# A change to a kernel

A Trainium2 kernel in Tile for eight cores. Each change is traced through the code before it is run; then its result is given, and at the end why.

## The inputs

From the reference program:

~~~python
D_MODEL = 1024
BATCH = 1
SEQ = 2048
DEPTH = 1
SSM_WIDTH = 512
SSM_GROUP = 16
SSM_GROUPS = SSM_WIDTH // SSM_GROUP
SSM_STATE = 64
ATT_HEADS = 8
ATT_HEAD_DIM = 64
ATT_WIDTH = ATT_HEADS * ATT_HEAD_DIM
KV_LATENT = 128
IDX_HEADS = 4
IDX_HEAD_DIM = 64
TOPK_MAX = 256
Q_BLOCK = 128
FFN_HIDDEN = ((-(-8 * D_MODEL // 3) + 255) // 256) * 256
IN_SIZES = (SSM_WIDTH, ATT_WIDTH, KV_LATENT, IDX_HEADS * IDX_HEAD_DIM, IDX_HEAD_DIM, IDX_HEADS, D_MODEL, D_MODEL)
D_IN = sum(IN_SIZES)
EPS = 1e-6
kernel_name = "hybrid_s5_dsa_swiglu_adaln"
~~~

The reference program's inputs, by name, type and shape, before any split over the cores:

~~~text
x: bfloat16 [1, 2048, 1024]
c: bfloat16 [1, 1024]
w_mod: bfloat16 [1, 1024, 6144]
b_mod: bfloat16 [1, 6144]
norm1_g: bfloat16 [1, 1024]
w_in: bfloat16 [1, 1024, 3524]
ssm_a_re: bfloat16 [1, 32, 64]
ssm_a_im: bfloat16 [1, 32, 64]
ssm_log_dt: bfloat16 [1, 32]
ssm_b_re: bfloat16 [1, 32, 64, 16]
ssm_b_im: bfloat16 [1, 32, 64, 16]
ssm_c_re: bfloat16 [1, 32, 16, 64]
ssm_c_im: bfloat16 [1, 32, 16, 64]
ssm_d: bfloat16 [1, 512]
w_ssm_glu: bfloat16 [1, 512, 2048]
b_ssm_glu: bfloat16 [1, 2048]
kv_norm_g: bfloat16 [1, 128]
idx_k_norm_g: bfloat16 [1, 64]
w_uk: bfloat16 [1, 128, 8, 64]
w_uv: bfloat16 [1, 128, 8, 64]
w_attn_proj: bfloat16 [1, 512, 1024]
w_out: bfloat16 [1, 1024, 1024]
norm2_g: bfloat16 [1, 1024]
w_ffn_gate: bfloat16 [1, 1024, 2816]
w_ffn_up: bfloat16 [1, 1024, 2816]
w_ffn_down: bfloat16 [1, 2816, 1024]
final_g: bfloat16 [1024]
~~~

## The kernel

This version passes the check below. Parts that the changes do not touch are left out, as marked.

~~~python
import math
import numpy as np
import concourse.bass as bass
from concourse import mybir
from concourse.replica_groups import PhysicalAddress, get_dma_mask_from_physical, logical_to_physical_core_id
F32 = mybir.dt.float32
BF16 = mybir.dt.bfloat16
F16 = mybir.dt.float16
ACT = mybir.ActivationFunctionType
OP = mybir.AluOpType
AX = mybir.AxisListType
CORES = ("core_a", "core_b", "hbm")
GROUPS = [list(range(8))]
# ... lines 14 to 17 left out
D, HID, TOPK = 1024, 2816, 256
C_XS, C_Q, C_IX, C_GA = 0, 512, 1024, 1476
N_IX = 452
SPAN = 2.0 ** 13
ACC = 2.0 ** -14
DELTA = SPAN * 2.0 ** -31
QS = 256.0
NEG_S = -3.0 * SPAN
# ... lines 26 to 37 left out
def kernel(tc, ins, outs):
    nc = tc.nc
    out = outs[0]
    vec, act, pool, pe, sp = nc.vector, nc.scalar, nc.gpsimd, nc.tensor, nc.sync
    import contextlib
    st = contextlib.ExitStack()
    with st:
        cst = st.enter_context(tc.sbuf_pool(name="cst", bufs=1))
# ... lines 46 to 53 left out
            return phase.enter_context(tc.sbuf_pool(name=name, bufs=1, reuse_waits="tile"))
        er = newpool("er")
        ps = st.enter_context(tc.psum_pool(name="ps", bufs=4))
        pl = st.enter_context(tc.psum_pool(name="pl", bufs=2))
        def T(shape, dt, name, p=cst, **kw):
            return p.tile(list(shape), dt, name=name, **kw)
        def mmps(name="mm"):
            return ps.tile([128, 512], F32, name=name, tag="mm")
        def allgather(dst, src, stream=None):
            with tc.collective(replica_groups=GROUPS, shared_outs=[dst], sems=1, stream=stream) as cc:
                (r,) = cc.sems
                n = len(src.shape) - 1
                f = " ".join("abcd"[:n])
                inc = cc.remote_dma_broadcast_einops(dst, src, remote_sem=r, repeat=f"R p {f} -> S p R {f}")
                cc.wait_inc(r, inc, acquire=[dst])
        def alltoall(dst, src, stream=None):
            with tc.collective(replica_groups=GROUPS, shared_outs=[dst], sems=1, stream=stream) as cc:
                (r,) = cc.sems
                inc = cc.remote_dma_broadcast_einops(
                    dst, src, remote_sem=r, rearrange="R (S c) f -> S (R c) f", sizes={"S": 8, "R": 8})
                cc.wait_inc(r, inc, acquire=[dst])
        ET = mybir.EngineType
        start = contextlib.ExitStack()
        start.enter_context(tc.manual_schedule(engines={ET.PE, ET.Activation, ET.DVE, ET.Pool, ET.SP}))
        crw = T([8, 128], BF16, "crw")
        sp.dma_start(crw[:], ins["c"][0].rearrange("(k p) -> k p", p=128))
        pid = sp.partition_id()
        lvals = nc.inline_tensor(np.repeat(np.arange(8, dtype=np.float32)[:, None], 128, 1).reshape(8, 128, 1))
        lval = T([128, 1], F32, "lval")
        sp.dma_start(lval[:], lvals[bass.ds(pid, 1)].rearrange("o p f -> (o p) f"))
        wmod = T([128, 8, 768], BF16, "wmod", er, tag="w0")
        wmv = ins["w_mod"][0].rearrange("(k p) n -> p k n", p=128)
        sp.dma_start(wmod[:, 0:4], wmv[:, 0:4])
        act.dma_start(wmod[:, 4:8], wmv[:, 4:8])
        x_sb = T([128, 2, D], BF16, "x_sb", big)
        xv = ins["x"][0].rearrange("(t j l) d -> l j t d", l=8, j=128)
        sp.dma_start(x_sb[:], xv[bass.ds(pid, 1)].rearrange("o j t d -> (o j) t d"))
        def wview(name, c0=None, c1=None):
            v = ins[name][0]
            if c0 is not None:
                v = v[:, c0:c1]
            return v.rearrange("(k p) n -> p k n", p=128)
        wix = T([128, 8, N_IX], BF16, "wix", er)
        idf = T([128, 128], F32, "idf")
        pool.memset(idf[:], 0.0)
        pool.affine_select(out=idf[:], in_=idf[:], compare_op=OP.not_equal, fill=1.0, base=0,
                           pattern=[[-1, 128]], channel_multiplier=1)
        mhalf = T([128, 8], F32, "mhalf")
        pool.memset(mhalf[:], -0.5)
        ddB = T([128, 8, 256], F32, "ddB", er)
        pool.iota(ddB[:], pattern=[[1, 8], [8, 256]], base=-1024, channel_multiplier=-8,
                  allow_small_or_imprecise_dtypes=True)
        rows = T([46, 128], BF16, "rows")
        pool.dma_start(rows[24:30, :], ins["b_mod"][0].rearrange("(k p) -> k p", p=128))
        pool.dma_start(rows[8:16, :], ins["norm1_g"][0].rearrange("(k p) -> k p", p=128))
        pool.dma_start(rows[16:24, :], ins["norm2_g"][0].rearrange("(k p) -> k p", p=128))
        pool.dma_start(rows[30:46, :], ins["b_ssm_glu"][0].rearrange("(k p) -> k p", p=128))
        pool.dma_start(rows[0:8, :], ins["final_g"].rearrange("(k p) -> k p", p=128))
        def bcast(ap_1d, n, name):
            t = T([128, n], BF16, name)
            pool.dma_start(t[:], ap_1d.unsqueeze(0).broadcast_to([128, n]))
# ... lines 115 to 120 stand in the diff
            v = ins[name][0].rearrange("(g s) " + pat + " -> s g " + pat, s=8)
            return v[bass.ds(pid, 1)].rearrange("o g " + pat + " -> (o g) " + pat)
        rws = T([12, 128], BF16, "rws")
        crow = T([64, 2, 2, 64], BF16, "crow")
        br = T([128, 4, 16], BF16, "br")
        bi = T([128, 4, 16], BF16, "bi")
        ldt = T([128, 4], BF16, "ldt")
        ldv = ins["ssm_log_dt"][0].rearrange("(g s) -> s g", s=8)[bass.ds(pid, 1)]
        sp.dma_start(ldt[:], ldv.broadcast_to([128, 4]))
        dre = mine("ssm_a_re", "p").unsqueeze(1).broadcast_to([4, 2, 64])
        dim_ = mine("ssm_a_im", "p").unsqueeze(1).broadcast_to([4, 2, 64])
        sp.dma_start(rws[0:4, :].rearrange("g (h p) -> g h p", h=2), dre)
        sp.dma_start(rws[4:8, :].rearrange("g (h p) -> g h p", h=2), dim_)
        dv = ins["ssm_d"][0].rearrange("(g s c) -> s g c", s=8, c=16)[bass.ds(pid, 1)].rearrange("o g c -> (o g) c")
        sp.dma_start(rws[8:12, :].rearrange("g (l c) -> g l c", l=8), dv.unsqueeze(1).broadcast_to([4, 8, 16]))
        for h in range(2):
            for bt, nm in ((br, "ssm_b_re"), (bi, "ssm_b_im")):
                sp.dma_start(bt[64 * h:64 * h + 64], mine(nm, "p c").rearrange("g p c -> p g c"))
        for i, nm in enumerate(("ssm_c_re", "ssm_c_im")):
            for g in range(4):
                sp.dma_start(crow[16 * g:16 * g + 16, i, 0, :], mine(nm, "c p")[g])
        idb = T([128, 128], BF16, "idb")
        vec.tensor_copy(idb[:], idf[:])
        ones_f = T([128, 128], F32, "ones_f")
        vec.memset(ones_f[:], 1.0)
        idh = T([128, 128], F16, "idh")
        vec.tensor_copy(idh[:], idf[:])
        ones_h = T([128, 128], F16, "ones_h")
        vec.memset(ones_h[:], 1.0)
        def rsqrt_pool(dst, src, w):
            pool.tensor_tensor(out=dst, in0=src, in1=mhalf[:, 0:w], op=OP.pow)
        tp = ps.tile([128, 512], BF16, name="tp", tag="mm")
        pe.transpose(tp[:, 0:8], crw[:, :], idb[0:8, 0:8])
        condf = T([128, 8], F32, "condf")
        act.activation(condf[:], tp[:, 0:8], ACT.Silu)
        cond2 = T([128, 8, 2], BF16, "cond2")
        vec.tensor_copy(cond2[:, :, 0], condf[:])
        vec.tensor_tensor(out=cond2[:, :, 1], in0=condf[:], in1=cond2[:, :, 0], op=OP.subtract)
        accA = T([128, 8, 128], F32, "accA", big)
        accB = T([128, 8, 256], F32, "accB", big, tag="accB")
        lvA = T([128, 1], F32, "lvA")
        vec.tensor_scalar(lvA[:], lval[:], -1024.0, None, op0=OP.add)
        ddd = T([128, 8, 128], F32, "ddd", er)
        dd2 = T([128, 8, 256], F32, "dd2", er)
        act.activation(dd2[:], ddB[:], ACT.Copy, scale=-DELTA * ACC)
        for acc, n, lv in ((accA, 128, lvA), (accB, 256, lval)):
            vec.tensor_scalar(acc[:], ddB[:, :, 0:n], lv[:, 0:1], NEG_S * ACC, op0=OP.is_gt, op1=OP.mult)
            if n == 128:
                vec.tensor_scalar(ddd[:], ddB[:, :, 0:n], 1024.0, -DELTA * ACC, op0=OP.add, op1=OP.mult)
                vec.tensor_tensor(out=acc[:], in0=acc[:], in1=ddd[:], op=OP.add)
        pms = []
        for kh in range(2):
            pm = pl.tile([128, 1024], F32, name="pm", tag="pb")
            for i in range(6):
                for k in range(4 * kh, 4 * kh + 4):
                    pe.matmul(pm[:, 2 * i:2 * i + 2], lhsT=wmod[:, k, 128 * i:128 * i + 128], rhs=cond2[:, k, :],
                              start=(k % 4 == 0), stop=(k % 4 == 3))
            pms.append(pm[:, 0:12].rearrange("p (i t) -> p i t", t=2))
        tp2 = ps.tile([128, 512], BF16, name="tp2", tag="mm")
        pe.transpose(tp2[:, 0:46], rows[:, :], idb[0:46, 0:46])
        mod6 = T([128, 6], F32, "mod6")
        m6 = T([128, 2, 6, 2], F32, "m6")
        vec.tensor_copy(m6[:, 0], pms[0])
        pvec = T([128, 46], F32, "pvec")
        vec.tensor_copy(pvec[:], tp2[:, 0:46])
        fg = pvec[:, 0:8]
        vec.tensor_tensor(out=m6[:, 1], in0=m6[:, 0], in1=pms[1], op=OP.add)
        vec.tensor_tensor(out=mod6[:], in0=m6[:, 1, :, 0], in1=pvec[:, 24:30], op=OP.add)
        vec.tensor_tensor(out=mod6[:], in0=mod6[:], in1=m6[:, 1, :, 1], op=OP.add)
        mod = T([128, 8, 6], F32, "mod")
        allgather(mod[:], mod6[:])
        actc = T([128, 3], F32, "actc")
        vec.memset(actc[:, 2:3], -MAGIC)
        vec.memset(actc[:, 0:1], 0.25)
        vec.memset(actc[:, 1:2], MAGIC)
        cuts = (2.0 * TOPK - 1024 - 1.5, TOPK - 0.5)
        edges = (-7.5 * DELTA, 2048.5 * DELTA)
        nedge = T([128, 2], F32, "nedge")
        cut4, edge4 = T([128, 4], F32, "cut4"), T([128, 4], F32, "edge4")
        for e in range(2):
            vec.memset(edge4[:, 2 * e:2 * e + 2], edges[e])
            for t in range(2):
# ... lines 203 to 227 stand in the diff
        xn = T([128, 2, D], F32, "xn", er)
        for t in range(2):
            act.activation(sq[t][:], x_sb[:, t, :], ACT.Square, accum_out=ssv[:, t:t + 1])
            vec.tensor_scalar(ssv[:, t:t + 1], ssv[:, t:t + 1], 1.0 / D, EPS, op0=OP.mult, op1=OP.add)
            rsqrt_pool(rs1[:, t:t + 1], ssv[:, t:t + 1], 1)
# ... lines 233 to 242 stand in the diff
        shift1, scale1, gate1 = modf[:, 0:8], modf[:, 8:16], modf[:, 16:24]
# ... lines 244 to 249 stand in the diff
        ul = T([128, 8, 256], BF16, "ul", er)
        pts_ = [pl.tile([128, 1024], F32, name="pix", tag="pb") for _ in range(2)]
        trs = {}
        def xtrans(t):
            for k in range(8):
                if t == 0 and k % 2 == 0:
                    tx = mmps("tx")
                    trs[k], trs[k + 1] = tx[:, 0:256], tx[:, 256:512]
                pe.transpose(trs[k][:, 128 * t:128 * t + 128], xn[:, t, 128 * k:128 * k + 128], idf[:])
        def proj(k):
            for t in range(2):
                for i, u in enumerate((uh, ul)):
                    pe.matmul(pts_[t][:, 0:N_IX], lhsT=u[:, k, 128 * t:128 * t + 128], rhs=wix[:, k, :],
                              start=(k == 0 and i == 0), stop=(k == 7 and i == 1))
        svec = T([128, 12], F32, "svec")
        svt = pts_[1][:, 512:524]
        xtrans(0)
        pe.matmul(svt, lhsT=rws[:, :], rhs=idb[0:12, 0:12], start=True, stop=True)
        xtrans(1)
        act.copy(svec[:], svt)
        trg = pt_("trg", (128, 4, 4, NP))
        are, aim = svec[:, 0:4], svec[:, 4:8]
        ar = pt_("ar", p=er)
        ptt(ar[:], are, dtv[:], OP.mult)
        tau = pt_("tau", p=er)
        ptt(tau[:], aim, dtv[:], OP.mult)
        pts(tau[:], tau[:], 1.0 / TWO_PI, None, OP.mult)
        rnd = pt_("rnd", p=er)
        pts(rnd[:], tau[:], MAGIC, MAGIC, OP.add, OP.subtract)
        ptt(tau[:], tau[:], rnd[:], OP.subtract)
        t8 = pt_("t8")
        pts(t8[:], tau[:], 8.0, None, OP.mult)
        pts(rnd[:], t8[:], MAGIC, MAGIC, OP.add, OP.subtract)
        ptt(t8[:], t8[:], rnd[:], OP.subtract)
        ang = pt_("ang", (128, 4, 4, NP), p=er)
        mg = pt_("mg", (128, 2, 4, NP))
        def outer(o, v, w):
            ptt(o, v.unsqueeze(1).broadcast_to([128, 4, NP]), w.unsqueeze(2).broadcast_to([128, 4, NP]), OP.mult)
        outer(ang[:, 0], nir[:], tau[:])
        outer(ang[:, 2], ni9[:], tau[:])
        for kd in (0, 2):
            pts(ang[:, kd], ang[:, kd], phi[:, kd // 2:kd // 2 + 1], None, OP.add)
        outer(mg[:, 0], nir[:], ar[:])
        outer(mg[:, 1], ni9[:], ar[:])
        for kd in (0, 2):
            pool.tensor_copy(ang[:, kd + 1], ang[:, kd])
            pts(ang[:, kd], ang[:, kd], 0.25, None, OP.add)
        angf = ang[:].rearrange("p a g n -> p (a g n)")
        rnd2 = pt_("rnd2", (128, 16 * NP), p=er)
        pts(rnd2[:], angf, MAGIC, MAGIC, OP.add, OP.subtract)
        ptt(angf, angf, rnd2[:], OP.subtract)
        lb = pt_("lb", (128, 2, 4))
        lba = pt_("lba", (128, 2, 4), p=er)
        pts(lba[:, 1], tau[:], 0.0, None, OP.add)
        pts(lba[:, 0], tau[:], 0.25, None, OP.add)
        lbr = pt_("lbr", (128, 2, 4), p=er)
        pts(lbr[:], lba[:], MAGIC, MAGIC, OP.add, OP.subtract)
        ptt(lba[:], lba[:], lbr[:], OP.subtract)
        pool.tensor_copy(crow[:, :, 1, :], crow[:, :, 0, :])
        for k in range(8):
            ut = T([128, 256], F32, "ut", wk, tag="w", bufs=11)
            act.activation(ut[:], trs[k], ACT.Identity, scale=a1[:, k:k + 1], bias=shift1[:, k:k + 1])
            vec.tensor_copy(uh[:, k, :], ut[:])
            vec.tensor_tensor(out=ul[:, k, :], in0=ut[:], in1=uh[:, k, :], op=OP.subtract)
            proj(k)
            if k == 3:
                wxs = wtile("wxs", [128, 8, 512], wview("w_in", C_XS, C_XS + 512), uh[:, 3, 0:1])
                wq = wtile("wq", [128, 8, 512], wview("w_in", C_Q, C_Q + 512), uh[:, 3, 0:1])
                wuk = T([128, 512], BF16, "wuk", big)
                sp.dma_start(wuk[:], ins["w_uk"][0].rearrange("c h d -> c (h d)"))
                wuv = T([128, 512], BF16, "wuv", big)
                sp.dma_start(wuv[:], ins["w_uv"][0].rearrange("c h d -> c (h d)"))
        act.activation(mg[:], mg[:], ACT.Exp)
        act.activation(trg[:].rearrange("p a g n -> p (a g n)"), angf, ACT.Sin, scale=TWO_PI)
        act.activation(lb[:], lba[:], ACT.Sin, scale=TWO_PI)
        vec.tensor_tensor(out=accB[:], in0=accB[:], in1=dd2[:], op=OP.add)
        xst = T([128, 4, 256], BF16, "xst", big, tag="xst")
        pxs = []
        def xs_proj(gp, g2):
            if g2 == 0:
                pxs.append(mmps("px"))
            g = 2 * gp + g2
            for k in range(8):
                pe.matmul(pxs[gp][:, 256 * g2:256 * g2 + 256], lhsT=wxs[:, k, 128 * g:128 * g + 128], rhs=uh[:, k, :], start=(k == 0), stop=(k == 7))
        def xs_copy(gp):
            act.copy(xst[:, 2 * gp:2 * gp + 2, :].rearrange("p a b -> p (a b)"), pxs[gp][:])
        xs_proj(0, 0)
        xs_proj(0, 1)
        kts = T([128, 256], F16, "kts", er)
        kvs = T([128, 512], F16, "kvs", er)
        stk, stc = T([128, 2], F32, "stk"), T([128, 2], F32, "stc")
        rk_, rc_ = T([128, 2], F32, "rk_"), T([128, 2], F32, "rc_")
        jq = T([128, 192], BF16, "jq")
        s8 = T([128, 2, 4], F32, "s8")
        r8 = T([128, 2, 4], F32, "r8")
        for t in range(2):
# ... lines 346 to 365 stand in the diff
        for t in range(2):
            act.activation(jq[:, 0:128], pts_[t][:, 0:128], ACT.Square, scale=128.0 ** -0.5, accum_out=stc[:, t:t + 1])
        KT = T([128, 8, 256], F16, "KT", big, tag="KT")
        allgather(KT[:], kts[:])
        inv_norm(1)
        vec.tensor_scalar(stc[:], stc[:], EPS, None, op0=OP.add)
        rsqrt_pool(rc_[:], stc[:], 2)
        xs_proj(1, 0)
        qhl = T([128, 2, 4, 256], F16, "qhl", big, tag="qhl")
        qhT, qlT = qhl[:, 0], qhl[:, 1]
        qls = []
        def q_ops(t):
            qn = T([128, 4, 64], F32, "qn", sml)
            qh = T([128, 4, 2, 64], F16, "qh", sml)
            qnb = qn[:].unsqueeze(2).broadcast_to([128, 4, 2, 64])
            qlo = T([128, 4, 2, 64], F16, "qlo", sml)
            qls.append(qlo)
            def tr(src, dst):
                th = ps.tile([128, 512], F16, name="thq", tag="mm")
                for h in range(4):
                    pe.transpose(th[:, 128 * h:128 * h + 128], src[:, h].rearrange("p a b -> p (a b)"), idh[:])
                return lambda: act.copy(dst[:, :, 128 * t:128 * t + 128], th[:].rearrange("p (h q) -> p h q", h=4))
# ... lines 388 to 394 stand in the diff
        wa = T([128, 2, 4], F32, "wa", sml)
        wsum = T([128, 2], F32, "wsum", sml)
        wn = T([128, 2, 4], F32, "wn", sml)
        lo = T([128, 2], F32, "lo", sml)
        qa[0]()
        qa[1]()
        qa[3]()()
        qa[2]()
        vec.tensor_tensor(out=wa[:], in0=s8[:], in1=r8[:], op=OP.mult)
        qb[0]()
        for t in range(2):
            vec.tensor_tensor(out=wa[:, t, :], in0=wa[:, t, :], in1=pts_[t][:, 448:452], op=OP.mult)
# ... lines 407 to 413 stand in the diff
        act.copy(kvs[:, 0:256], cth[:, 0:256])
        kv = T([128, 8, 512], F16, "kv", big)
# ... lines 416 to 422 stand in the diff
        vec.tensor_scalar(wsum[:], wsum[:], 1e-30, None, op0=OP.add)
        vec.reciprocal(wsum[:], wsum[:])
# ... lines 425 to 436 stand in the diff
        pw2 = T([128, NIT + 1], F32, "pw2")
        sp.dma_start(pw2[:], ptab[:, :])
        idx9 = T([128, 9], F32, "idx9")
        pool.iota(idx9[:], pattern=[[2, 9]], base=0, channel_multiplier=0, allow_small_or_imprecise_dtypes=True)
# ... lines 441 to 464 stand in the diff
                pi = mmps("pi") if step % 2 == 0 else pl.tile([128, 1024], F32, name="pi", tag="pb")[:, 0:512]
                kr = KT[:, r0:r0 + rs_, 0:n]
                pv = pi if step % 2 else pi[:]
                pe.matmul(pv, lhsT=qhT[:, h, 128 * t:128 * t + 128], rhs=kr, start=True, stop=False)
                pe.matmul(pv, lhsT=qlT[:, h, 128 * t:128 * t + 128], rhs=kr, start=False, stop=True)
# ... lines 470 to 476 stand in the diff
            tcp = ps.tile([128, 512], BF16, name="tcp", tag="mm")
            pe.transpose(tcp[:, 0:64], crow[:, i].rearrange("p a b -> p (a b)"), idb[0:64, 0:64])
            act.copy(crt[:, i].rearrange("p g c -> p (g c)"), tcp[:, 0:64])
            act.mul(crn[:, i].rearrange("p g c -> p (g c)"), tcp[:, 0:64], -1.0)
        score(0, 0, 2)
        qb_copies = [qb[3](), qb[4]()]
        score(0, 2, 4)
# ... lines 484 to 490 stand in the diff
        score(1, 6, 7)
# ... lines 492 to 501 stand in the diff
        def tiny(name, w=1):
            return T([128, w], F32, name, sml, tag=name, bufs=2)
        def countA(neg_thr, c, jk=jkA):
            act.activation(jk[:], accs[0], ACT.Sign, scale=1.0 / ACC, bias=neg_thr, accum_out=c)
        cs2 = T([128, 2, 2], F32, "cs2", sml)
        for e in range(2):
            countA(nedge[:, e:e + 1], cs2[:, e, 0:1])
        act.activation(lng[:, 0], lng[:, 1], ACT.Identity, bias=actc[:, 0:1])
        lnrs = {}
        for hf in (0, 1):
# ... lines 512 to 528 stand in the diff
        cim = pt_("cim", p=md)
        ptt(cre[:], lm1[:], are, OP.mult)
        ptt(tq[:], lb[:, 1], aim, OP.mult)
        ptt(cre[:], cre[:], tq[:], OP.add)
        ptt(cre[:], cre[:], den[:], OP.mult)
        ptt(cim[:], lb[:, 1], are, OP.mult)
        ptt(tq[:], lm1[:], aim, OP.mult)
        ptt(cim[:], cim[:], tq[:], OP.subtract)
        ptt(cim[:], cim[:], den[:], OP.mult)
        def bc16(a):
            return a.unsqueeze(2).broadcast_to([128, 4, 16])
        bbr = pt_("bbr", (128, 4, 16), p=md)
        bbi = pt_("bbi", (128, 4, 16), p=md)
        tb = pt_("tb", (128, 4, 16), p=md)
        ptt(bbr[:], br[:], bc16(cre[:]), OP.mult)
        ptt(tb[:], bi[:], bc16(cim[:]), OP.mult)
        ptt(bbr[:], bbr[:], tb[:], OP.subtract)
        ptt(bbi[:], bi[:], bc16(cre[:]), OP.mult)
        ptt(tb[:], br[:], bc16(cim[:]), OP.mult)
        ptt(bbi[:], bbi[:], tb[:], OP.add)
        WET = T([128, 4, 8, 16], BF16, "WET", md)
        WSWT = T([128, 4, 8, 16], BF16, "WSWT", md)
        WY = T([128, 4, 9, 16], BF16, "WY", md)
        WY2 = T([128, 4, 9, 16], BF16, "WY2", md)
        def pair(dst, n, terms, op):
            os_ = []
            for q, (kd, coef) in enumerate(terms):
                o = T([128, 4, 9, 16], F32, f"pr{q}", md, tag=f"pr{q}")
                ptt(o[:, :, 0:n, :], coef.unsqueeze(2).broadcast_to([128, 4, n, 16]),
                    trg[:, kd, :, 0:n].unsqueeze(3).broadcast_to([128, 4, n, 16]), OP.mult)
                os_.append(o[:, :, 0:n, :])
            ptt(dst[:], os_[0], os_[1], op)
        pair(WET, 8, ((0, bbr[:]), (1, bbi[:])), OP.subtract)
        X = T([128, 4, 256], BF16, "X", big, tag="X")
        alltoall(X[:].rearrange("p g j -> p (g j)"), xst[:].rearrange("p g j -> p (g j)"))
        pair(WSWT, 8, ((1, bbr[:]), (0, bbi[:])), OP.add)
        for hf in (0, 1):
            ptt(lng[:, hf], lng[:, hf], lnrs[hf][:], OP.subtract)
        pair(WY, 9, ((2, crt[:, 0]), (3, crt[:, 1])), OP.subtract)
        def f_cst():
            act.activation(cst_t[:], lng[:], ACT.Sin, scale=TWO_PI)
        CTt, STt = cst_t[:, 0], cst_t[:, 1]
        wide = T([128, 2048], F32, "wide", md)
        w16 = wide[:].bitcast(F16)
        y16, j16 = w16[:, 0:2048], w16[:, 2048:4096]
        def countB(thr, c):
            vec.tensor_scalar(j16, y16, thr, None, op0=OP.is_ge, op1=OP.add, accum_out=c)
        wukT = T([128, 4, 128], BF16, "wukT", md)
        qT = T([128, 4, 256], F16, "qT", md, tag="zc")
        qlat = T([128, 8, 256], F16, "qlat", big)
        qlv = qlat[:].rearrange("p (a b) j -> p a b j", b=2)
        def f_wuk():
            tw = ps.tile([128, 512], BF16, name="tw", tag="mm")
            for hp in range(4):
                pe.transpose(tw[:, 128 * hp:128 * hp + 128], wuk[:, 128 * hp:128 * hp + 128], idb[:])
            act.copy(wukT[:].rearrange("p a b -> p (a b)"), tw[:])
        def f_q(gp):
            pq = mmps("pq")
            for g2 in range(2):
                hp = 2 * gp + g2
                for k in range(8):
                    pe.matmul(pq[:, 256 * g2:256 * g2 + 256], lhsT=wq[:, k, 128 * hp:128 * hp + 128], rhs=uh[:, k, :],
# ... lines 591 to 602 left out
        def f_gmm(i):
            pgs[i] = pg = pl.tile([128, 1024], F32, name="pg", tag="pb")
            for f in range(4):
                for k in range(8):
                    pe.matmul(pg[:, 256 * f:256 * f + 256], lhsT=wg[i][:, k, 128 * f:128 * f + 128], rhs=uh[:, k, :],
# ... lines 608 to 613 left out
        def f_row():
            tpm = ps.tile([128, 512], BF16, name="tpm", tag="mm")
            pe.transpose(tpm[0:24, 0:128], m24[:], idb[:])
# ... lines 617 to 619 left out
            sp.dma_start(gbc[:], scr.unsqueeze(0).broadcast_to([128, 3, D]))
        wes = {}
        def f_we(src, nm):
            dst = T([128, 4, 128], BF16, nm, md, tag="wsw" if nm == "WSW" else nm)
# ... lines 624 to 629 left out
        WT = T([128, 4, 128], BF16, "WT", md)
        def f_toep():
            fpad = T([128, 4, 240], BF16, "fpad", md)
            ypad = T([128, 4, 256], BF16, "ypad", md)
# ... lines 634 to 637 left out
            ss["dgd"] = dgd = T([128, 4, 128], BF16, "dgd", md, tag="dgd")
            for g in range(4):
                pts(dgd[:, g, :], idf[:], svec[:, 8 + g:9 + g], None, OP.mult)
# ... lines 641 to 651 left out
        def f_ep(gp):
            if gp == 0:
                ss["Ep"] = T([128, 4, 256], F32, "Ep", md, tag="Ep")
                ss["Zs"] = T([128, 4, 256], F32, "Zs", md, tag="lnr")
                pool.memset(ss["Zs"][:, :, 0:1], 0.0)
            pe1, pe2 = mmps("pe1"), mmps("pe2")
            for g2 in range(2):
                g = 2 * gp + g2
                pe.matmul(pe1[:, 256 * g2:256 * g2 + 256], lhsT=wes["WE"][:, g, :], rhs=X[:, g, :], start=True, stop=True)
                pe.matmul(pe2[:, 256 * g2:256 * g2 + 256], lhsT=wes["WSW"][:, g, :], rhs=X[:, g, :], start=True, stop=True)
            sl = slice(2 * gp, 2 * gp + 2)
            t1 = T([128, 512], F32, "t1", md, tag="rl", bufs=RLB)
# ... lines 664 to 666 left out
            ptt(ev, ev, t1[:], OP.add)
        def f_zs(gp):
            Ep, Zs = ss["Ep"], ss["Zs"]
            for g in (2 * gp, 2 * gp + 1):
                vec.tensor_tensor_scan(out=Zs[:, g, 1:256], data0=m8[:, g:g + 1].broadcast_to([128, 255]), data1=Ep[:, g, 0:255],
                                       initial=0.0, op0=OP.mult, op1=OP.add)
            if gp == 0:
                ss["zc"] = T([128, 4, 256], BF16, "zc", md, tag="zc")
                ss["zsn"] = T([128, 4, 256], BF16, "zsn", md, tag="zsn")
# ... lines 676 to 678 left out
            ptt(ss["zc"][:, sl, 1:256], Zs[:, sl, 1:256], CTt[:, sl, 0:255], OP.mult)
            ptt(ss["zsn"][:, sl, 1:256], Zs[:, sl, 1:256], STt[:, sl, 0:255], OP.mult)
        gy = T([128, 4, 256], BF16, "gy", big, tag="xst")
        def f_y(gp):
            py = mmps("py")
            for g2 in range(2):
                g = 2 * gp + g2
                o = py[:, 256 * g2:256 * g2 + 256]
                pe.matmul(o, lhsT=WT[:, g, :], rhs=X[:, g, :], start=True, stop=False)
# ... lines 688 to 697 left out
        vec.tensor_scalar(y16, accs[1], 1.0 / ACC, None, op0=OP.mult)
# ... lines 699 to 703 left out
        vec.tensor_tensor(out=lt_[:], in0=csf, in1=cut4[:], op=OP.is_lt)
        vec.tensor_tensor(out=ge[:], in0=csf, in1=cut4[:], op=OP.is_ge)
        for m6_, on, big_ in ((m6lo, lt_, NEG), (m6hi, ge, -NEG)):
            vec.scalar_tensor_tensor(out=m6_[:, 0:2].rearrange("p e t -> p (e t)"), in0=on[:], scalar=big_, in1=edge4[:], op0=OP.mult, op1=OP.add)
        vec.tensor_reduce(out=lo2[:], in_=m6lo[:].rearrange("p e t -> p t e"), axis=AX.X, op=OP.max)
        vec.tensor_reduce(out=hi2[:], in_=m6hi[:].rearrange("p e t -> p t e"), axis=AX.X, op=OP.min)
        vec.tensor_tensor(out=wd2[:], in0=hi2[:], in1=lo2[:], op=OP.subtract)
# ... lines 711 to 713 left out
        vec.scalar_tensor_tensor(out=tt1[:], in0=wd2[:, 1:2], scalar=0.5, in1=lo2[:, 1:2], op0=OP.mult, op1=OP.add)
        vec.scalar_tensor_tensor(out=ttA[:], in0=wd2[:, 0:1], scalar=-0.5, in1=lo2[:, 0:1], op0=OP.mult, op1=OP.subtract)
# ... lines 716 to 729 left out
        def stepA_move():
            if itA[0] < NITA:
                nt = tiny("ntA")
                vec.scalar_tensor_tensor(out=nt[:], in0=state[0][2][:], scalar=state[0][1][:, itA[0]:itA[0] + 1], in1=state[0][0][:],
                                         op0=OP.subtract, op1=OP.add)
                state[0][0] = nt
        for i in range(NIT):
# ... lines 737 to 749 left out
            vec.scalar_tensor_tensor(out=tn[:], in0=dl[:], scalar=wt[:, ix:ix + 1], in1=tt, op0=OP.subtract, op1=OP.add)
# ... lines 751 to 753 left out
            if ib == NST - 1:
                th_ = tiny("thB")
                vec.tensor_scalar(th_[:], tn[:], wt[:, ib:ib + 1], None, op0=OP.add)
                if loB is None:
# ... lines 758 to 763 left out
                if loB is None:
                    vec.tensor_tensor(out=l2[:], in0=tn[:], in1=fz[:], op=OP.subtract)
                else:
                    vec.scalar_tensor_tensor(out=l2[:], in0=tn[:], scalar=fz[:, 0:1], in1=loB, op0=OP.subtract, op1=OP.add)
                w2 = tiny("w2B")
                vec.scalar_tensor_tensor(out=w2[:], in0=fz[:], scalar=2.0, in1=wt[:, ib:ib + 1], op0=OP.mult, op1=OP.add)
                if i + 1 < NIT:
# ... lines 771 to 773 left out
                    vec.tensor_scalar(y16, accs[1], 1.0 / ACC, loB, op0=OP.mult, op1=OP.subtract)
# ... lines 775 to 777 left out
            for fn in fill.get(i, ()):
                fn()
# ... lines 780 to 783 left out
        def finish(t):
            tot = 1024 * (t + 1)
            if t == 0:
                loA = tiny("loA")
                vec.scalar_tensor_tensor(out=loA[:], in0=state[0][0][:], scalar=-1.0, in1=state[0][2][:], op0=OP.mult, op1=OP.subtract)
                state[0] = [loA, state[0][1][:, NITA - 1:NITA]]
            lo, wd_ = state[t]
            nhi = tiny(f"nhi{t}")
            vec.tensor_scalar(nhi[:], lo[:], -1.0, wd_[:, 0:1], op0=OP.mult, op1=OP.subtract)
            hi = tiny(f"hi{t}")
            vec.tensor_scalar(hi[:], lo[:], wd_[:, 0:1], ACC, op0=OP.add, op1=OP.mult)
            low = tiny(f"low{t}")
            vec.scalar_tensor_tensor(out=low[:], in0=wd_[:, 0:1], scalar=-0.5, in1=lo[:], op0=OP.mult, op1=OP.add)
            c = tiny(f"ch{t}", t + 1)
            def count(i):
                jk = jkA if t == 1 else T([128, 1024], BF16, "jkC", at, tag="hn", bufs=2)
                act.activation(jk[:], accs[t][:, 1024 * i:1024 * i + 1024], ACT.Sign, scale=1.0 / ACC, bias=nhi[:, 0:1], accum_out=c[:, i:i + 1])
            counts[t] = count
            if t == 1:
                y = wide
                vec.scalar_tensor_tensor(out=y[:], in0=accs[t], scalar=hi[:, 0:1], in1=accs[t], op0=OP.is_ge, op1=OP.subtract, reverse1=True)
            else:
                y = T([128, 1024], F32, "yA", big, tag="KT")
# ... lines 807 to 813 left out
            if t == 1:
                pool.tensor_tensor(out=rk[:], in0=rk[:], in1=c[:, 1:2], op=OP.subtract)
            pool.tensor_scalar(rk[:], rk[:], 16.0, None, op0=OP.min)
            oh = tiny(f"oh{t}", 9)
            pool.tensor_scalar(oh[:], idx9[:], rk[:, 0:1], None, op0=OP.subtract)
# ... lines 819 to 830 left out
            vec.scalar_tensor_tensor(out=thr[:], in0=low[:], scalar=ACC, in1=thr[:], op0=OP.mult, op1=OP.max)
# ... lines 832 to 843 left out
        wglu = [wtile(f"wglu{i}", [128, 2, 2048], wview("w_ssm_glu")[:, 2 * i:2 * i + 2, :]) for i in range(2)]
        wap = wtile("wap", [128, 4, 1024], wview("w_attn_proj"))
        wo = [wtile(f"wo{i}", [128, 4, 1024], wview("w_out")[:, 4 * i:4 * i + 4, :]) for i in range(2)]
        GY = T([128, 4, 256], BF16, "GY", big, tag="X")
# ... lines 848 to 850 left out
        pool.tensor_scalar(hb[:], pvec[:, 38:46], 0.5, None, op0=OP.mult)
        next(finB)
        def glu(f):
# ... lines 854 to 860 left out
            act.activation(sg[:], pv[:, 256:512], ACT.Tanh, scale=0.5, bias=hb[:, f:f + 1])
            sv = T([128, 256], F32, "sv", wk, tag="w", bufs=11)
            act.activation(sv[:], pv[:, 0:256], ACT.Identity, bias=pvec[:, 30 + f:31 + f])
# ... lines 864 to 870 left out
        def logits_half(n, hf):
# ... lines 872 to 875 left out
            for q2 in range(2):
                r0 = (hf * 2 + q2) * rsl
                pe.matmul(pb[:, 512 * q2:512 * q2 + 512], lhsT=qlat[:, h, 128 * t:128 * t + 128],
                          rhs=cT[:, r0:r0 + rsl, 0:w], start=True, stop=True)
# ... lines 880 to 895 left out
        at = newpool("at")
        attT = T([128, 4, 256], BF16, "attT", big)
        pairs, oTs = {}, {}
        def a_mask(n):
# ... lines 900 to 903 left out
            for hf, pb in enumerate(hs[n]["pb"]):
                m1 = T([128, 1], F32, "m1", sml, tag="m1", bufs=6)
                vec.tensor_tensor_reduce(out=ng[:, o + 1024 * hf:o + 1024 * hf + 1024], in0=pb[:], in1=mbs[t][:, 1024 * hf:1024 * hf + 1024],
                                         scale=-1.0, scalar=m0, op0=OP.add, op1=OP.min, accum_out=m1[:])
                m0 = m1[:, 0:1]
            hs[n].update(ng=ng, m=m0)
        def a_exp(n):
# ... lines 911 to 916 left out
            act.activation(P[:, o:o + tot], hs[n]["ng"][:, o:o + tot], ACT.Exp, scale=-1.0, bias=hs[n]["m"],
# ... lines 918 to 928 left out
        def a_evict(n, dve=False):
            t, h = heads[n]
            for k8, tr in enumerate(hs[n]["tr"]):
# ... lines 932 to 975 left out
        u2s = [T([128, 4, 256], BF16, "u2a", big, tag="KT"), T([128, 4, 256], BF16, "u2b", big, tag="qhl")]
# ... lines 977 to 1010 left out
        def m_sq(t, q, c0, c1):
            sqh = T([128, 768], BF16, "sqh", at, tag="sqh")
            act.activation(sqh[:, 0:c1 - c0], h[:, t, c0:c1], ACT.Square, scale=D ** -0.5, accum_out=ms["v", t][:, q:q + 1])
        def m_norm(t):
# ... lines 1015 to 1019 left out
            if t == 1:
                act.activation(hn[:], h[:, t, :], ACT.Copy, scale=r[:, 0:1])
# ... lines 1022 to 1031 left out
        def m_u2e(t):
            for k in range(8):
                o, i_ = u2(k, 128 * t, 128 * t + 128), ms["tu"][k // 4][:, 128 * (k % 4):128 * (k % 4) + 128]
                if (k >= 4) != (t == 1):
                    act.activation(o, i_, ACT.Identity, scale=a2[:, k:k + 1], bias=shift2[:, k:k + 1])
                else:
                    vec.tensor_scalar(o, i_, a2[:, k:k + 1], shift2[:, k:k + 1], op0=OP.mult, op1=OP.add)
# ... lines 1039 to 1044 left out
        for s in range(16):
# ... lines 1046 to 1063 left out
            if p is not None:
# ... lines 1065 to 1179 left out
        def tail(t, ob):
            hf = T([128, D], F32, "hf", lt, tag="hf", bufs=2)
# ... lines 1182 to 1184 left out
            for i, (c0, c1) in enumerate(cols[t]):
# ... lines 1186 to 1189 left out
                if i >= n - 2:
                    a = 0 if i == n - 2 else c0
                    act.activation(sqt[:, 0:c1 - a], h[:, t, a:c1], ACT.Square, scale=D ** -0.5, accum_out=v[:, i - n + 2:i - n + 3])
                (vec if i == n - 1 else pool).tensor_tensor(out=hf[:, cs], in0=h[:, t, cs], in1=gbc[:, 2, cs], op=OP.mult)
# ... lines 1194 to 1196 left out
            for i, o in enumerate(ob):
                src = hf[:, osz[t] * i:osz[t] * i + osz[t]]
                if i % 2:
                    act.activation(o[:], src, ACT.Copy, scale=r[:, 0:1])
# ... lines 1201 to 1228 left out
~~~

## The check

Each version is built for the chip and then run in the instruction-level simulator with its race detector on. The run must end, and the outputs must be finite and agree with the reference within bounds. A version can fail by a data race, a semaphore race, a deadlock, NaN or inf, wrong values, a read of memory that it has not written, or a refusal by the build. The simulator fills memory that was never written with NaN and refuses most reads of bytes that still belong to an earlier tile. Tile gives a tile its slot at its first write; tiles of one tag take their slots in the order in which the code first writes them, while other ready work may be reordered; a deadlock over slots is found when the kernel is built.

## Change 1, to the kernel above

~~~diff
--- before.py
+++ after.py
@@ -115,6 +115,25 @@
             return t
         gc = bcast(ins["kv_norm_g"][0], 128, "gc")
         gk = bcast(ins["idx_k_norm_g"][0], 64, "gk")
+        def pt_(name, shape=(128, 4), p=cst):
+            return T(list(shape), F32, name, p)
+        def ptt(o, a, b, op):
+            pool.tensor_tensor(out=o, in0=a, in1=b, op=op)
+        def pts(o, a, s1, s2, o1, o2=None):
+            if o2 is None:
+                pool.tensor_scalar(o, a, s1, None, op0=o1)
+            else:
+                pool.tensor_scalar(o, a, s1, s2, op0=o1, op1=o2)
+        ni9 = pt_("ni9", (128, 9), p=er)
+        pool.iota(ni9[:], pattern=[[1, 9]], base=0, channel_multiplier=0, allow_small_or_imprecise_dtypes=True)
+        phi = pt_("phi", (128, 2), p=er)
+        pool.memset(phi[:], 0.0)
+        pool.memset(phi[64:128, 0:1], -0.25)
+        pool.memset(phi[64:128, 1:2], 0.25)
+        NP = 9
+        nir = pt_("nir", (128, NP), p=er)
+        pool.iota(nir[:], pattern=[[-1, NP]], base=7, channel_multiplier=0, allow_small_or_imprecise_dtypes=True)
+        pool.memset(nir[:, 8:9], 0.0)
         pool.memset(wix[:, 0, 0:1], 0.0)
         sp.dma_start(wix[:], wview("w_in", C_IX, C_IX + N_IX))
         def mine(name, pat):
@@ -203,25 +222,6 @@
                 vec.memset(cut4[:, 2 * e + t:2 * e + t + 1], cuts[t])
         for e in range(2):
             vec.memset(nedge[:, e:e + 1], -edges[e])
-        def pt_(name, shape=(128, 4), p=cst):
-            return T(list(shape), F32, name, p)
-        def ptt(o, a, b, op):
-            pool.tensor_tensor(out=o, in0=a, in1=b, op=op)
-        def pts(o, a, s1, s2, o1, o2=None):
-            if o2 is None:
-                pool.tensor_scalar(o, a, s1, None, op0=o1)
-            else:
-                pool.tensor_scalar(o, a, s1, s2, op0=o1, op1=o2)
-        ni9 = pt_("ni9", (128, 9), p=er)
-        pool.iota(ni9[:], pattern=[[1, 9]], base=0, channel_multiplier=0, allow_small_or_imprecise_dtypes=True)
-        phi = pt_("phi", (128, 2), p=er)
-        pool.memset(phi[:], 0.0)
-        pool.memset(phi[64:128, 0:1], -0.25)
-        pool.memset(phi[64:128, 1:2], 0.25)
-        NP = 9
-        nir = pt_("nir", (128, NP), p=er)
-        pool.iota(nir[:], pattern=[[-1, NP]], base=7, channel_multiplier=0, allow_small_or_imprecise_dtypes=True)
-        pool.memset(nir[:, 8:9], 0.0)
         ssv = T([128, 2], F32, "ssv")
         sq = [T([128, D], BF16, f"sq{t}", er) for t in range(2)]
         rs1 = T([128, 2], F32, "rs1")
@@ -233,10 +233,10 @@
             vec.tensor_scalar(xn[:, t, :], x_sb[:, t, :], rs1[:, t:t + 1], None, op0=OP.mult)
         dtv = T([128, 4], F32, "dtv")
         act.activation(dtv[:], ldt[:], ACT.Exp)
-        def wtile(name, shape, view, after=None):
+        def wtile(name, shape, view, after=None, eng=vec):
             t = T(shape, BF16, name, ring, tag="w", bufs=RING)
             if after is not None:
-                vec.tensor_copy(t[:, 0, 0:1], after)
+                eng.tensor_copy(t[:, 0, 0:1], after)
             sp.dma_start(t[:], view)
             return t
         modf = mod[:].rearrange("p r i -> p (r i)")
@@ -244,6 +244,11 @@
         shift2, scale2, gate2 = modf[:, 24:32], modf[:, 32:40], modf[:, 40:48]
         a1 = T([128, 8], F32, "a1")
         vec.scalar_tensor_tensor(out=a1[:], in0=scale1, scalar=1.0, in1=pvec[:, 8:16], op0=OP.add, op1=OP.mult)
+        m24 = T([128, 24], BF16, "m24")
+        for i, g_ in enumerate((gate1, gate2, fg)):
+            vec.tensor_copy(m24[:, 8 * i:8 * i + 8], g_)
+        a2 = T([128, 8], F32, "a2")
+        vec.scalar_tensor_tensor(out=a2[:], in0=scale2, scalar=1.0, in1=pvec[:, 16:24], op0=OP.add, op1=OP.mult)
         gkm = T([128, 1], F32, "gkm")
         vec.tensor_reduce(out=gkm[:], in_=gk[:], axis=AX.X, op=OP.max, apply_absolute_value=True)
         uh = T([128, 8, 256], BF16, "uh", big)
@@ -346,20 +351,23 @@
             act.activation(jq[:, 128:192], pts_[t][:, 384:448], ACT.Square, scale=0.125, accum_out=stk[:, t:t + 1])
         vec.tensor_scalar(stk[:], stk[:], EPS, None, op0=OP.add)
         rsqrt_pool(rk_[:], stk[:], 2)
-        for t in range(2):
+        def q_squares(t):
             for h in range(4):
                 act.activation(jq[:, 0:64], pts_[t][:, 128 + 64 * h:192 + 64 * h], ACT.Square, accum_out=s8[:, t, h:h + 1])
+        q_squares(0)
         def inv_norm(t):
             vec.tensor_scalar(s8[:, t], s8[:, t], 1e-30, None, op0=OP.add)
             rsqrt_pool(r8[:, t], s8[:, t], 4)
         kth = ps.tile([128, 1024], F16, name="kth", tag="mm")
         kn = T([128, 2, 64], F32, "kn", sml)
         kc = T([128, 2, 128], F16, "kc", sml)
+        cnf = T([128, 2, 128], F32, "cnf", er)
         for t in range(2):
             vec.scalar_tensor_tensor(out=kn[:, t], in0=pts_[t][:, 384:448], scalar=rk_[:, t:t + 1], in1=gk[:], op0=OP.mult, op1=OP.mult)
+        q_squares(1)
         vec.tensor_copy(kc[:, :, 0:64], kn[:])
+        vec.tensor_tensor(out=kc[:, :, 64:128], in0=kn[:], in1=kc[:, :, 0:64], op=OP.subtract)
         inv_norm(0)
-        vec.tensor_tensor(out=kc[:, :, 64:128], in0=kn[:], in1=kc[:, :, 0:64], op=OP.subtract)
         for t in range(2):
             pe.transpose(kth[:, 128 * t:128 * t + 128], kc[:, t], idh[:])
         act.copy(kts[:], kth[:, 0:256])
@@ -388,7 +396,7 @@
             return [lambda: vec.scalar_tensor_tensor(out=qn[:], in0=pts_[t][:, 128:384].rearrange("p (h d) -> p h d", d=64), scalar=QS,
                                                      in1=r8[:, t, :].unsqueeze(2).broadcast_to([128, 4, 64]), op0=OP.mult, op1=OP.mult),
                     lambda: vec.tensor_copy(qh[:], qnb),
-                    lambda: vec.tensor_tensor(out=qlo[:], in0=qnb, in1=qh[:], op=OP.subtract),
+                    lambda: (vec, pool)[t].tensor_tensor(out=qlo[:], in0=qnb, in1=qh[:], op=OP.subtract),
                     lambda: tr(qh, qhT), lambda: tr(qlo, qlT)]
         qa, qb = q_ops(0), q_ops(1)
         wrow = T([128, 2, 4], F32, "wrow")
@@ -407,7 +415,8 @@
         qa[4]()()
         xs_proj(1, 1)
         for t in range(2):
-            vec.scalar_tensor_tensor(out=kvs[:, 256 + 128 * t:384 + 128 * t], in0=pts_[t][:, 0:128], scalar=rc_[:, t:t + 1], in1=gc[:], op0=OP.mult, op1=OP.mult)
+            act.activation(cnf[:, t], pts_[t][:, 0:128], ACT.Copy, scale=rc_[:, t:t + 1])
+        pool.tensor_tensor(out=kvs[:, 256:512].rearrange("p (t c) -> p t c", t=2), in0=cnf[:], in1=gc[:].unsqueeze(1).broadcast_to([128, 2, 128]), op=OP.mult)
         cth = ps.tile([128, 1024], F16, name="cth", tag="mm")
         for t in range(2):
             pe.transpose(cth[:, 128 * t:128 * t + 128], kvs[:, 256 + 128 * t:384 + 128 * t], idh[:])
@@ -416,7 +425,6 @@
         allgather(kv[:], kvs[:])
         cT = kv[:, :, 0:256]
         cN = kv[:, :, 256:512].rearrange("p r (t c) -> p r t c", t=2)
-        xs_copy(0)
         vec.tensor_reduce(out=wsum[:], in_=wa[:], axis=AX.X, op=OP.add, apply_absolute_value=True)
         qb[1]()
         vec.tensor_scalar(wsum[:], wsum[:], gkm[:, 0:1], 8.5, op0=OP.mult, op1=OP.mult)
@@ -425,12 +433,7 @@
         for t in range(2):
             vec.tensor_scalar(wrow[:, t, :], wa[:, t, :], wsum[:, t:t + 1], SPAN * ACC / QS, op0=OP.mult, op1=OP.mult)
         qb[2]()
-        m24 = T([128, 24], BF16, "m24")
-        for i, g_ in enumerate((gate1, gate2, fg)):
-            vec.tensor_copy(m24[:, 8 * i:8 * i + 8], g_)
-        a2 = T([128, 8], F32, "a2")
-        vec.scalar_tensor_tensor(out=a2[:], in0=scale2, scalar=1.0, in1=pvec[:, 16:24], op0=OP.add, op1=OP.mult)
-        wg = [wtile(f"wg{i}", [128, 8, 512], wview("w_in", C_GA + 512 * i, C_GA + 512 * (i + 1)), KT[:, 0, 0:1]) for i in range(4)]
+        wg = [wtile(f"wg{i}", [128, 8, 512], wview("w_in", C_GA + 512 * i, C_GA + 512 * (i + 1)), KT[:, 0, 0:1], pool) for i in range(4)]
         wgv, wuv_ = wview("w_ffn_gate"), wview("w_ffn_up")
         wdv = ins["w_ffn_down"][0].rearrange("(k p) n -> p k n", p=128)
         ptab = nc.inline_tensor(np.repeat((2.0 ** -np.arange(NIT + 1, dtype=np.float32))[None], 128, 0))
@@ -441,24 +444,24 @@
         mone = T([128, 4], F32, "mone")
         pool.memset(mone[:], -1.0)
         m6lo, m6hi = T([128, 3, 2], F32, "m6lo"), T([128, 3, 2], F32, "m6hi")
-        low_edge = [
-            lambda: vec.tensor_scalar(wn[:], wrow[:], 0.0, None, op0=OP.min),
-            lambda: vec.tensor_reduce(out=lo[:], in_=wn[:], axis=AX.X, op=OP.add),
-            lambda: vec.tensor_scalar(lo[:], lo[:], gkm[:, 0:1], 8.02 * QS / ACC, op0=OP.mult, op1=OP.mult),
-            lambda: vec.tensor_scalar(m6lo[:, 2], lo[:], -(2.0 ** -10) * SPAN, None, op0=OP.add),
-            lambda: vec.tensor_scalar(m6hi[:, 2], lo[:], (1.0 - 2.0 ** -10) * SPAN, None, op0=OP.add)]
         md = newpool("md")
         lng = T([128, 2, 4, 256], F32, "lng", md)
         nio = pt_("nio", (128, 256), p=md)
         pool.iota(nio[:], pattern=[[1, 256]], base=0, channel_multiplier=0, allow_small_or_imprecise_dtypes=True)
         for g in range(4):
             pts(lng[:, 1, g, :], nio[:], t8[:, g:g + 1], None, OP.mult)
+        pts(wn[:], wrow[:], 0.0, None, OP.min)
+        ptt(wn[:, :, 0:2], wn[:, :, 0:2], wn[:, :, 2:4], OP.add)
+        ptt(lo[:], wn[:, :, 0], wn[:, :, 1], OP.add)
+        pts(lo[:], lo[:], gkm[:, 0:1], 8.02 * QS / ACC, OP.mult, OP.mult)
+        pts(m6lo[:, 2], lo[:], -(2.0 ** -10) * SPAN, None, OP.add)
+        pts(m6hi[:, 2], lo[:], (1.0 - 2.0 ** -10) * SPAN, None, OP.add)
         tiles = ((accA, 128, 1024), (accB, 256, 2048))
         def score(t, s0=0, s1=99):
             step = -1
             acc, n, tot = tiles[t]
             rs_ = 512 // n
-            for h, r0 in [(h, r0) for q in range(0, 8, 2 * rs_) for h in range(4) for r0 in (q, q + rs_)]:
+            for h, r0 in [(h, r0) for q in range(8 - 2 * rs_, -1, -2 * rs_) for h in range(4) for r0 in (q, q + rs_)]:
                 step += 1
                 if not s0 <= step < s1:
                     continue
@@ -470,7 +473,11 @@
                 rl = T([128, 512], F32, "rl", md, tag="rl", bufs=RLB)
                 act.activation(rl[:], pv, ACT.Relu)
                 av = acc[:, r0:r0 + rs_, :].rearrange("p r j -> p (r j)")
-                vec.scalar_tensor_tensor(out=av, in0=rl[:], scalar=wrow[:, t, h:h + 1], in1=av, op0=OP.mult, op1=OP.add)
+                if t == 1 and r0 == 6:
+                    act.activation(rl[:], rl[:], ACT.Copy, scale=wrow[:, t, h:h + 1])
+                    pool.tensor_tensor(out=av, in0=av, in1=rl[:], op=OP.add)
+                else:
+                    vec.scalar_tensor_tensor(out=av, in0=rl[:], scalar=wrow[:, t, h:h + 1], in1=av, op0=OP.mult, op1=OP.add)
         crt = pt_("crt", (128, 2, 4, 16), p=md)
         crn = pt_("crn", (128, 2, 4, 16), p=md)
         def ctab(i):
@@ -484,7 +491,19 @@
         qb_copies[0]()
         score(0, 4, 6)
         qb_copies[1]()
+        xs_copy(0)
         score(0, 6)
+        for hf in range(2):
+            ptt(trg[:, 2 * hf:2 * hf + 2], trg[:, 2 * hf:2 * hf + 2], mg[:, hf].unsqueeze(1).broadcast_to([128, 2, 4, NP]), OP.mult)
+        ptt(lb[:], lb[:], mg[:, 1, :, 1].unsqueeze(1).broadcast_to([128, 2, 4]), OP.mult)
+        m8 = pt_("m8", p=md)
+        pool.tensor_copy(m8[:], mg[:, 1, :, 8])
+        den = pt_("den", p=md)
+        tq = pt_("tq", p=md)
+        ptt(den[:], are, are, OP.mult)
+        ptt(tq[:], aim, aim, OP.mult)
+        ptt(den[:], den[:], tq[:], OP.add)
+        pool.tensor_tensor(out=den[:], in0=den[:], in1=mone[:], op=OP.pow)
         score(1, 0, 2)
         xs_copy(1)
         score(1, 2, 6)
@@ -492,10 +511,7 @@
         ctab(0)
         score(1, 7, 10)
         ctab(1)
-        for i, fn in enumerate(low_edge):
-            score(1, 10 + i, 11 + i)
-            fn()
-        score(1, 15, 16)
+        score(1, 10)
         accs = [a[:].rearrange("p r j -> p (r j)") for a in (accA, accB)]
         cst_t = lng
         jkA = T([128, 1024], BF16, "jkA", md, tag="rl", bufs=RLB)
@@ -512,17 +528,6 @@
             lnrs[hf] = T([128, 4, 256], F32, f"lnr{hf}", md, tag=("lnr", "Ep")[hf])
             act.activation(lnrs[hf][:], lng[:, hf], ACT.Identity, bias=actc[:, 1:2])
             act.activation(lnrs[hf][:], lnrs[hf][:], ACT.Identity, bias=actc[:, 2:3])
-        for hf in range(2):
-            ptt(trg[:, 2 * hf:2 * hf + 2], trg[:, 2 * hf:2 * hf + 2], mg[:, hf].unsqueeze(1).broadcast_to([128, 2, 4, NP]), OP.mult)
-        ptt(lb[:], lb[:], mg[:, 1, :, 1].unsqueeze(1).broadcast_to([128, 2, 4]), OP.mult)
-        m8 = pt_("m8", p=md)
-        pool.tensor_copy(m8[:], mg[:, 1, :, 8])
-        den = pt_("den", p=md)
-        tq = pt_("tq", p=md)
-        ptt(den[:], are, are, OP.mult)
-        ptt(tq[:], aim, aim, OP.mult)
-        ptt(den[:], den[:], tq[:], OP.add)
-        pool.tensor_tensor(out=den[:], in0=den[:], in1=mone[:], op=OP.pow)
         lm1 = pt_("lm1", p=md)
         pts(lm1[:], lb[:, 0], -1.0, None, OP.add)
         cre = pt_("cre", p=md)
~~~

### Trace

1. Hunks in order.
 - 115: `pt_`, `ptt`, `pts`, `ni9`, `phi`, `nir`, `NP` move up on Pool (pool er).
 - 203: the same block is removed.
 - 233: `wtile` gains `eng=vec`.
 - 244: `m24` and `a2` move up on DVE.
 - 346: `q_squares(0)` and `q_squares(1)` split around `kn`; new `cnf` [128,2,128] F32 in er; the `kc` subtract moves before `inv_norm(0)`.
 - 388: `qlo` for t=1 goes to Pool.
 - 407: the `kvs` right half goes through ACT into `cnf`, then a Pool multiply.
 - 416: `xs_copy(0)` is removed here.
 - 425: `m24`/`a2` leave; the `wg` marker copies go to Pool (tag w).
 - 441: `low_edge` becomes Pool ops on `wn`, `lo`, `m6lo`, `m6hi`; the `score` loop runs q downwards.
 - 470: r0 == 6 of t=1 accumulates on ACT and Pool.
 - 484: `xs_copy(0)` comes after `qb_copies[1]()`; the `trg`/`lb`/`m8`/`den` block is placed after `score(0, 6)`.
 - 492 and 512: the `low_edge` loop and the old block leave.

2. Moved names. `pt_` uses `cst` as its default and `er` explicitly; both exist before line 115. `NP` is bound before `nir`. `phi` is memset whole, then on 64:128, all on Pool and tracked as one tile. The first readers are the later `outer` and `pts` calls. Closed by `er = newpool("er")` standing earlier.

3. `m24` and `a2` at 244. They read `gate1`, `gate2`, `scale2`, `fg` and `pvec`. `gate1` and `gate2` are bound a few lines above, and `pvec` and `fg` before the gather of `mod`. Every operand has a writer.

4. Does `s8[:, 1]` reach `inv_norm(1)` written? `q_squares(1)` is traced after the `kn` loop, and `inv_norm(1)` after `allgather(KT[:], kts[:])`, so the writer is earlier. `inv_norm(0)` touches only `s8[:, 0]`. The wait comes from the tracked dependency.

5. `cnf`. ACT reads PSUM `pts_[t][:, 0:128]` with a per-partition scale `rc_`, a legal form. The Pool multiply then has only SBUF operands: `cnf`, `gc` broadcast to [128,2,128], and output `kvs` viewed as [128,2,128]. The Trainium skill's PSUM page bars GpSimd from PSUM, and no new Pool instruction names a PSUM tile: `qlo` reads `qn` and `qh`, both in `sml`.

6. Low edge. `wn` is [128,2,4]; adding columns 2:4 into 0:2 and then 0 plus 1 gives the four-head sum that the reduce gave. `lo` times `gkm` times the constant has the same factors, and `m6lo[:, 2]` and `m6hi[:, 2]` are [128,2]. Values agree apart from rounding order.

7. Score loop. For t=0: n=128, rs_=4, `range(0, -1, -8)` gives q=0, 8 steps with r0 in (0, 4). For t=1: rs_=2, `range(4, -1, -4)` gives q=4 then 0, 16 steps: first h0 r0=4, h0 r0=6; middle step 8 is h0 r0=0; last step 15 is h3 r0=2. All ranks and heads are covered once. r0==6 occurs at steps 1, 3, 5, 7, where Pool adds SBUF `rl` into `av`, a column range disjoint from the DVE ones.

8. The removed `xs_copy(0)`: which wait goes with it? It is the last reader of `pxs[0]`, a tile of `ps` tag "mm", and `ps` has `bufs=4`. Its slot cannot be released until that copy runs. The live "mm" tiles need a count.
 - `xs_proj(0, 0)`: px0 live (1).
 - `kth`: freed by `act.copy(kts[:], kth[:, 0:256])`.
 - `xs_proj(1, 0)`: px1 live (2); its reader `xs_copy(1)` comes after `score(1, 0, 2)`.
 - `qa[3]()()` and `qa[4]()()`: each thq is written and copied at once, so freed.
 - `cth`: freed by `act.copy(kvs[:, 0:256], cth[:, 0:256])`.
 - `score(0, 0, 2)`: step 0 takes `mmps("pi")` (3), freed by its Relu; step 1 uses `pl`.
 - `qb_copies = [qb[3](), qb[4]()]`: two `thq` tiles are transposed into; each call returns a lambda, so the copies are not issued yet. Live: px0, px1, thq, thq (4).
 - `score(0, 2, 4)`: step 2 is even, so `mmps("pi")` asks for a fifth slot.

9. Who can free one? px0 needs `xs_copy(0)`, traced after `qb_copies[1]()`. px1 needs `xs_copy(1)`, later still. The first thq needs `qb_copies[0]()`, traced after `score(0, 2, 4)`; the second is later. All four releases are `act.copy` instructions behind the step-2 `act.activation(rl[:], pv, ACT.Relu)` on ACT. That Relu reads the `pi` whose first matmul lacks a slot.

10. Could ACT take a copy ahead of the Relu? `start.enter_context(tc.manual_schedule(engines={ET.PE, ET.Activation, ET.DVE, ET.Pool, ET.SP}))` holds the listed engines to code order, and no printed line up to the scores closes `start`. The skill's PSUM page also has ScalarE's queue strict FIFO. So Relu waits for matmul, matmul for a slot, and the slot for a copy behind the Relu.

11. Cross-check with the earlier version: `xs_copy(0)` came right after the `kv` gather, so at step 2 the live set was px1, thq, thq, plus `pi`: exactly four. The count agrees with `bufs=4` and leaves no spare slot, so delaying that one copy overfills the tag.

12. Remaining places. The `wg` marker copies on Pool read `KT` after its gather has been issued, and write `wg` slots whose number `RING` is left out; no claim is made there. The `trg`/`lb` block on Pool reads `mg`, `trg` and `lb`, written by ACT before the scores, and `mone`, memset earlier; `md` is already open. The `trg`/`lb` block stands after step 8's point in the code.

13. Weighing: the values, shapes and engines of the moved work hold up. The slot cycle on tag "mm" does not depend on timing, since four tiles are pinned by copies queued behind the fifth tile's reader. The forecast is a deadlock over PSUM slots, expected to be found when the kernel is built.

Verdict before the run: it deadlocks (chance of passing: 5 in 100).

### Result

The version deadlocked.

~~~text
concourse.bass_interp.DeadlockException: Deadlock detected!
Tile pi_650 (needed by I-651, InstMatmult from kernel.py::471) is waiting for a slot of tag 'mm' of pool 'ps' (bufs=4); all of that tag's slots are held by px_458, px_520, thq_640, thq_645.
If the tiles on a line above must be live at the same time, raise bufs= for their tag or give some of them another tag.
Core 0, ins I-652, InstMatmult from kernel.py::472 deadlocked waiting for instruction I-651, InstMatmult from kernel.py::471 to start in instruction I-652
Core 0, ins I-654, InstActivation from kernel.py::474 deadlocked waiting for instruction I-652, InstMatmult from kernel.py::472 to complete in instruction I-654
Core 0, ins I-655, InstTensorScalarPtr from kernel.py::480 deadlocked waiting for instruction I-654, InstActivation from kernel.py::474 to complete in instruction I-655
Core 0, ins I-657, InstMatmult from kernel.py::471 deadlocked waiting for instruction I-652, InstMatmult from kernel.py::472 to start in instruction I-657
Core 0, ins I-658, InstMatmult from kernel.py::472 deadlocked waiting for instruction I-657, InstMatmult from kernel.py::471 to start in instruction I-658
Core 0, ins I-660, InstActivation from kernel.py::474 deadlocked waiting for instruction I-658, InstMatmult from kernel.py::472 to complete in instruction I-660
Core 0, ins I-660, InstActivation from kernel.py::474 deadlocked waiting for instruction I-654, InstActivation from kernel.py::474 to start in instruction I-660
Core 0, ins I-661, InstTensorScalarPtr from kernel.py::480 deadlocked waiting for instruction I-660, InstActivation from kernel.py::474 to complete in instruction I-661
Core 0, ins I-661, InstTensorScalarPtr from kernel.py::480 deadlocked waiting for instruction I-655, InstTensorScalarPtr from kernel.py::480 to start in instruction I-661
Core 0, ins I-662, InstTensorCopy from kernel.py::395 deadlocked waiting for instruction I-66
~~~

## Trying a fix

Step 8 found it. `pi_650` is the step-2 `pi` of `score(0, 2, 4)`; `px_458`, `px_520`, `thq_640` and `thq_645` fill tag 'mm' of 'ps' (bufs=4), and I-654 is its Relu. One release must precede that Relu; an earlier `xs_copy(0)`, still among the scores, supplies it.

~~~diff
--- before.py
+++ after.py
@@ -487,4 +487,5 @@
             act.mul(crn[:, i].rearrange("p g c -> p (g c)"), tcp[:, 0:64], -1.0)
         score(0, 0, 2)
+        xs_copy(0)
         qb_copies = [qb[3](), qb[4]()]
         score(0, 2, 4)
@@ -492,5 +493,4 @@
         score(0, 4, 6)
         qb_copies[1]()
-        xs_copy(0)
         score(0, 6)
         for hf in range(2):
~~~

After `score(0, 0, 2)` only the two `px` tiles are pinned. With `xs_copy(0)` there, step 2 holds `px_520`, two `thq` tiles and `pi`: four of four, as in the passing version. Each later `thq` copy lowers the count, and `xs_copy(1)` precedes the `ctab` tiles. Left over are faults that the deadlock may have hidden: likely enough `ring` slots behind the Pool markers, and rounding of the low edge. None shows in the printed code. Chance of passing: 88 in 100.

The patched version passed the check.

The run confirms that one release ahead of step 2 clears the deadlock, and shows no second fault; the patched version was not run on a chip. The patch cures the fault and adds no wait. It gives up only the place of `xs_copy(0)` behind the two held-back `thq` copies. By the count, the line directly before `score(0, 2, 4)` would serve too. The remark on `ring` slots guesses at the unprinted `RING`.

## Why change 1 failed

The deciding rule comes from the message and the code: tiles of one tag that are live at once may not outnumber its slots, and under `tc.manual_schedule` a copy that stands behind the waiting tile's reader on the same engine cannot run early to free one. Before the change, `xs_copy(0)` right after the `kv` gather gave its slot back before the scores began. The build stops while the instructions are being ordered, so no program exists and nothing reaches a chip.

The trace in hindsight. The forecast was right. Steps 8 to 10 decided it and hold when recounted, and step 11 holds as well. Step 12 left the `wg` slots open because `RING` is not printed; the patched version leaves the `wg` lines alone and passes, so the doubt is settled for this check only. Steps 4 to 6, on values and operands, are supported by the same pass, though no run tested them alone.

To carry over. When a copy that empties a PSUM tile is moved later in a manually scheduled kernel, count the live tiles of its tag at each allocation it now follows, including tiles whose copies are held back in lambdas, against `bufs`.
